# A change to a kernel

A Trainium2 kernel in raw Bass. Each change is traced through the code before it is run; then its result is given, and at the end why.

## The inputs

From the reference program:

~~~python
D_MODEL = 1024
BATCH = 1
SEQ = 1024
DEPTH = 1
D_MIX = D_MODEL
NSA_HEADS = 8
NSA_KV_HEADS = 2
NSA_HEAD_DIM = 64
NSA_WIDTH = NSA_HEADS * NSA_HEAD_DIM
NSA_KV_WIDTH = NSA_KV_HEADS * NSA_HEAD_DIM
CMP_LEN = 32
CMP_STRIDE = 16
CMP_HIDDEN = 2 * NSA_HEAD_DIM
SLC_BLOCK = 64
SLC_TOPN = 16
WINDOW = 512
Q_BLOCK = 128
HG_HEADS = 4
HG_KEY_DIM = 128
HG_VAL_DIM = 128
HG_WIDTH = HG_HEADS * HG_VAL_DIM
HG_CHUNK = 64
ROPE_THETA = 500000.0
ROT_DIM = NSA_HEAD_DIM // 4
D_FF = 4 * D_MODEL
EPS = 1e-6
NEG = -1e30
IN_SPLITS = (NSA_WIDTH, NSA_KV_WIDTH, NSA_KV_WIDTH, NSA_KV_WIDTH, NSA_KV_WIDTH,
             NSA_KV_WIDTH, NSA_KV_WIDTH, NSA_HEADS * 3,
             HG_HEADS * HG_KEY_DIM, HG_HEADS * HG_KEY_DIM, HG_WIDTH, HG_WIDTH)
D_IN = sum(IN_SPLITS)
kernel_name = 'hymba_nsa_hgrn2_block'
_drawn_inputs = setup_inputs
def setup_inputs(seed: int = 0) -> dict:
    key = jax.random.key(seed)
    ks = jax.random.split(key, 18)
    f32 = jnp.float32
    def w(k, shape, fan_in):
        return jax.random.normal(k, shape, f32) * fan_in ** -0.5
    def gain(k, shape):
        return 1.0 + 0.02 * jax.random.normal(k, shape, f32)
    L = DEPTH
    return {
        'x': jax.random.normal(ks[0], (BATCH, SEQ, D_MODEL), f32),
        'attn_norm': gain(ks[1], (L, D_MODEL)),
        'w_in': w(ks[2], (L, D_MODEL, D_IN), D_MODEL),
        'q_norm': gain(ks[3], (L, NSA_HEAD_DIM)),
        'k_norm': gain(ks[4], (L, NSA_HEAD_DIM)),
        'cmp_pe_k': 0.02 * jax.random.normal(ks[5], (L, CMP_LEN, NSA_HEAD_DIM), f32),
        'cmp_w1_k': w(ks[6], (L, CMP_LEN * NSA_HEAD_DIM, CMP_HIDDEN), CMP_LEN * NSA_HEAD_DIM),
        'cmp_w2_k': w(ks[7], (L, CMP_HIDDEN, NSA_HEAD_DIM), CMP_HIDDEN),
        'cmp_pe_v': 0.02 * jax.random.normal(ks[8], (L, CMP_LEN, NSA_HEAD_DIM), f32),
        'cmp_w1_v': w(ks[9], (L, CMP_LEN * NSA_HEAD_DIM, CMP_HIDDEN), CMP_LEN * NSA_HEAD_DIM),
        'cmp_w2_v': w(ks[10], (L, CMP_HIDDEN, NSA_HEAD_DIM), CMP_HIDDEN),
        'nsa_out_norm': gain(ks[11], (L, NSA_WIDTH)),
        'hgrn_lb': 0.5 * jax.random.normal(ks[12], (L + 1, HG_HEADS * HG_KEY_DIM), f32),
        'hgrn_out_norm': gain(ks[13], (L, HG_VAL_DIM)),
        'w_out': w(ks[14], (L, D_MIX, D_MODEL), D_MIX),
        'mlp_norm': gain(ks[15], (L, D_MODEL)),
        'w_mlp_in': w(ks[16], (L, D_MODEL, D_FF), D_MODEL),
        'w_mlp_out': w(ks[17], (L, D_FF, D_MODEL), D_FF),
    }
def setup_inputs(seed=0):
    import zlib
    import numpy as np
    out = dict(_drawn_inputs(seed))
    spreads = {}
    factors = {'attn_norm': 3.052,
     'q_norm': 7.249,
     'k_norm': 8.0,
     'cmp_pe_k': 47.903,
     'nsa_out_norm': 36.96,
     'hgrn_out_norm': 7.829,
     'mlp_norm': 11.148,
     'cmp_pe_v': 8.0}
    for name, (base, spread) in spreads.items():
        noise = np.random.default_rng([zlib.crc32(name.encode()), seed]).standard_normal(out[name].shape)
        drawn = base * np.exp(spread * noise) if base else spread * noise
        out[name] = __import__('jax').numpy.asarray(drawn.astype(out[name].dtype))
    for name, factor in factors.items():
        out[name] = (out[name] * factor).astype(out[name].dtype)
    return out
~~~

## The kernel

This version passes the check below. Parts that the changes do not touch are left out, as marked.

~~~python
import numpy as np
import concourse.bass as bass
from concourse import mybir
F32 = mybir.dt.float32
F32R = mybir.dt.float32r
BF16 = mybir.dt.bfloat16
I32 = mybir.dt.int32
ALU = mybir.AluOpType
ACT = mybir.ActivationFunctionType
AX = mybir.AxisListType.X
P = 128
S = 1024
D = 1024
NT = S // P
KC = D // P
NH, NG, DK = 8, 2, 64
HPG = NH // NG
CMP_LEN, CMP_STRIDE = 32, 16
NCMP = (S - CMP_LEN) // CMP_STRIDE + 1
NCP = NCMP + 1
CMP_STEPS = CMP_LEN // 2
WIN_T = 512 // P
HH = 4
FF = 4096
BW = 512
EPS = 1e-6
NEG = -1e30
Q0, KC0, VC0, KS0, VS0, KW0, VW0, GT0 = 0, 512, 640, 768, 896, 1024, 1152, 1280
NSAW = 1304
HQ0, HI0 = NSAW, NSAW + 1024
NHEADCOL = KW0 // DK + NG
TAIL = NSAW - 2 * BW
LEVELS = [64, 32, 16, 8, 4, 2, 1]
NF = FF // BW
def as_bf16(a):
    return np.ascontiguousarray((a.view(np.uint32) >> 16).astype(np.uint16))
def constants():
    pos = np.arange(S, dtype=np.float32)
    inv = (np.float32(500000.0) ** (-np.arange(0, 16, 2, dtype=np.float32) / np.float32(16))).astype(np.float32)
    ang = (pos[:, None] * inv[None, :]).astype(np.float32)
    rope = np.concatenate([np.cos(ang), np.sin(ang)], axis=1).astype(np.float32)
    i = np.arange(P)
    eye = np.eye(P, dtype=np.float32)
    masks = np.zeros((P, 3 * P), np.float32)
    masks[:, 0:P] = eye
    masks[:, P:2 * P] = np.where(i[None, :] <= i[:, None], 0.0, NEG)
    masks[:, 2 * P:] = np.where(i[None, :] > i[:, None], 0.0, NEG)
    t = (np.arange(NT)[:, None] * P + i[None, :])
    end = np.arange(NCP) * CMP_STRIDE + CMP_LEN - 1
    ok = (end[None, None, :] <= t[:, :, None]) & (np.arange(NCP) < NCMP)[None, None, :]
    cmask = np.where(ok, 0.0, NEG).transpose(1, 0, 2).reshape(P, NT * NCP).astype(np.float32)
    valid = (t >= CMP_LEN - 1).T.astype(np.float32)
    tree = np.zeros((P, (len(LEVELS) + 1) * P), np.int32)
    for n, b in enumerate(LEVELS):
        same = (i[:, None] // (2 * b)) == (i[None, :] // (2 * b))
        tree[:, n * P:(n + 1) * P] = same & (i[:, None] % (2 * b) < b) & (i[None, :] % (2 * b) >= b)
    tree[:, len(LEVELS) * P:] = np.eye(P)
    return {"c_rope": rope, "c_eye": eye, "c_masks": as_bf16(masks), "c_cmask": as_bf16(cmask),
            "c_valid": np.ascontiguousarray(valid), "c_tree": tree}
class Steps:
    def __init__(self, sem):
        self.sem, self.base, self.n = sem, 0, 0
    def mark(self, ins):
        self.n += 1
        return ins.then_inc(self.sem, 1)
    def now(self):
        return self.base + self.n
    def wait(self, eng):
        eng.wait_ge(self.sem, self.now())
    def enter(self, trip, per):
        self.start, self.per = self.base + self.n, per
        self.base, self.n = trip * per + self.start, 0
    def leave(self, trips):
        assert self.n == self.per, (self.n, self.per)
        self.base, self.n = self.start + trips * self.per, 0
# ... lines 76 to 115 left out
    def place(self):
        last = [-1] * S_BANKS
        self.banks, self.before = [], []
        for j, (kind, _, _, tiles) in enumerate(self.items):
            choices = [[b] for b in range(S_BANKS)] if len(tiles) <= 4 else [[b, b + 1] for b in range(S_BANKS - 1)]
            mine = min(choices, key=lambda c: (any(self.output_near(last[b], j) for b in c), max(last[b] for b in c)))
            self.banks.append(mine)
            self.before.append([last[b] for b in mine if last[b] >= 0])
            for b in mine:
                last[b] = j
    def output_near(self, u, j):
        near = u >= 0 and self.items[u][0] == "cmp" and j < u + AHEAD + 3
        return near
    def pair(self, j):
        hh, k = divmod(j, self.per_head)
        return NT * hh + (k - 1) // 2
    def pair_end(self, n):
        return (NT + 1) * (n // NT) + 2 + n % NT
    def _prep(self, hh):
        self.prep[hh] = [len(self.groups), len(self.groups) + 1]
        for half in range(2):
            self.groups.append(dict(item=None, hh=hh, half=half, n=4))
PREP_AT = 9
NEXT_AT = 27
FIRST = 10
PT_SLOTS = 10
P_SLOTS = 4
AHEAD = 3
S_BANKS = 4
T_BANK = 4
O_BANK = 6
D_SLOTS, E_SLOTS, X_SLOTS = 4, 3, 4
A_BANKS = (0, 1, 5, 6)
def program(nc, x, attn_norm, w_in, q_norm, k_norm, cmp_pe_k, cmp_w1_k, cmp_w2_k, cmp_pe_v, cmp_w1_v,
# ... lines 150 to 152 left out
    base = (nc.sbuf_base + 31) // 32 * 32
    def sb(name, shape, dt, offset=None):
        if offset is None:
            n = 2 if dt == BF16 else 4
            for k in shape[1:]:
                n *= k
            n = (n + 31) // 32 * 32
            offset = at["small"]
            at["small"] += n
        return nc.alloc_sbuf_tensor_at(name, list(shape), dt, offset=base + offset)
    HT_H = sb("hT_high", [P, KC, S], F32R, 0)
    HT_L = sb("hT_low", [P, KC, S], F32R, 32768)
    RING = 4
    w_raw = sb("w_raw", [P, RING, BW], F32, 65536)
    w_high = sb("w_high", [P, RING, BW], F32R, 73728)
    w_low = sb("w_low", [P, RING, BW], F32R, 81920)
    NSA_AT, FM_AT, HV_AT = 90112, 131840, 164608
# ... lines 170 to 182 left out
    KS_H = sb("k_high", [P, 2, NG, S], F32R, 0)
    KS_L = sb("k_low", [P, 2, NG, S], F32R, 16384)
    QT = sb("q_stack", [P, 2, S], F32R, 32768)
# ... lines 186 to 202 left out
    hst = sb("hgrn_state", [P, BW], F32, 53248)
    hDe = sb("hgrn_dend", [P, BW], F32, 55296)
    hEe = sb("hgrn_eend", [P, 2, BW], F32, 57344)
    hone = sb("hgrn_reset", [P, 2 * BW], F32, 61440)
    x1 = sb("x1", [P, NT, D], F32, FM_AT)
    row2 = sb("mixed_rows", [P, 2, D], F32, 197376)
    h1_H = sb("hidden_high", [P, 4, S], F32R, NSA_AT)
    h1_L = sb("hidden_low", [P, 4, S], F32R, NSA_AT + 16384)
    relu = sb("relu", [P, 4, BW], F32, HV_AT)
    relu2 = sb("relu_squared", [P, 4, BW], F32, HV_AT + 8192)
    junk2 = sb("squares2", [P, 2, D], F32, HV_AT + 16384)
    gain2 = sb("mlp_gain", [P, D], F32, HV_AT + 24576)
    rope = sb("rope", [P, NT, 16], F32)
    eye = sb("eye", [P, P], F32)
    qg = sb("q_gain", [P, DK], F32)
    kg = sb("k_gain", [P, DK], F32)
    gates = sb("gates", [P, NT, 24], F32)
# ... lines 220 to 236 left out
    ps = nc.alloc_psum_tensor("ps", [P, 8, BW], F32)
    ps_bf = None
    def sem(name):
        return nc.alloc_semaphore(name)
# ... lines 241 to 243 left out
    w_loaded = [sem(f"w_loaded{i}") for i in range(RING)]
    w_highs = sem("w_highs")
    w_split = sem("w_split")
    w_used = sem("w_used")
# ... lines 248 to 315 left out
    res_out = sem("residual_out")
    wo_full = sem("w_out_full")
    sum2_ready = sem("sum2_ready")
    m1_full = sem("hidden_full")
    m1_out = sem("hidden_out")
    sqd = sem("hidden_squared")
    h_high = sem("hidden_high_ready")
    h_low = sem("hidden_low_ready")
    m2_full = sem("mlp_out_full")
    out_sent = sem("out_sent")
    waits_passed = [sem("pool_waits_passed"), sem("dve_waits_passed")]
    NCONST = 12
    def stand_alone(eng):
        eng.sem_inc(waits_passed[eng is nc.vector])
    chunk_no = {"sp": 0, "pool": 0, "pe": 0}
    def load_chunk(eng, n, j, src, width=BW, first=False):
        if not first:
            eng.wait_ge(w_split, n + j - RING + 1)
        eng.dma_start(w_raw[:, j % RING, 0:width], src).then_inc(w_loaded[j % RING], 16)
    def split_chunk(eng, n, n4, j, width=BW, first=False):
        s = j % RING
        eng.wait_ge(w_loaded[s], (n4 + j // RING + 1) * 16)
        if not first:
            eng.wait_ge(w_used, n + j - RING + 1)
        stand_alone(eng)
        eng.tensor_copy(w_high[:, s, 0:width], w_raw[:, s, 0:width]).then_inc(w_highs, 1)
        eng.wait_ge(w_highs, n + j + 1)
        eng.tensor_tensor(w_low[:, s, 0:width], w_raw[:, s, 0:width],
                          w_high[:, s, 0:width].bitcast(F32), ALU.subtract).then_inc(w_split, 1)
    def three_passes(out_ap, a_hl, b_hl, first, last):
        ins = None
        for n, (i, j) in enumerate(((0, 0), (0, 1), (1, 0))):
            ins = nc.tensor.matmul(out_ap, a_hl[i], b_hl[j], start=first and n == 0, stop=last and n == 2)
        return ins
    def chunk_signals(ins, b, k, full):
        if b == 7:
            ins.then_inc(w_used, 1)
        elif k == KC - 1:
            ins.then_inc(full, 1)
    def rows_chunk(pe, n, j, width, full, bank_free=None):
        s, k = j % RING, j % KC
        pe.wait_ge(w_split, n + j + 1)
        for t in range(NT):
            if k == 0 and bank_free is not None:
                bank_free(t)
            a = [h[:, k, t * P:(t + 1) * P] for h in (HT_H, HT_L)]
            b = [w[:, s, 0:width] for w in (w_high, w_low)]
            chunk_signals(three_passes(ps[:, t, 0:width], a, b, k == 0, k == KC - 1), t, k, full)
    def cols_chunk(pe, n, j, full, bank_free=None):
        s, k = j % RING, j % KC
        pe.wait_ge(w_split, n + j + 1)
        for b in range(8):
            c, half = divmod(b, 2)
            if k == 0 and bank_free is not None:
                bank_free(b)
            a = [w[:, s, c * P:(c + 1) * P] for w in (w_high, w_low)]
            r = [h[:, k, half * BW:(half + 1) * BW] for h in (HT_H, HT_L)]
            chunk_signals(three_passes(ps[:, b, :], a, r, k == 0, k == KC - 1), b, k, full)
    def transpose_rows(pe, r, t, src):
        pe.wait_ge(rows_ready, NT * r + t + 1)
        for j in range(2):
            n = 2 * t + j
            if n >= 4:
                pe.wait_ge(rows_low, 16 * r + n - 3)
            for q in range(4):
                c = 4 * j + q
                ins = nc.tensor.transpose(ps[:, n % 4, q * P:(q + 1) * P], src[:, t % 2, c * P:(c + 1) * P], eye[:])
            ins.then_inc(rowsT_done, 1)
    def hT_slice(h, j, t):
        return h[:, 4 * j:4 * j + 4, t * P:(t + 1) * P]
    def bank4(b):
        return ps[:, b, :].rearrange("p (q c) -> p q c", q=4)
    def high_half(act, r, n, j, t):
        act.wait_ge(rowsT_done, 16 * r + n + 1)
        nc.scalar.activation(hT_slice(HT_H, j, t), bank4(n % 4), ACT.Copy).then_inc(rows_high, 1)
    def low_half(dve, r, n, j, t):
        dve.wait_ge(rows_high, 16 * r + n + 1)
        nc.vector.tensor_tensor(hT_slice(HT_L, j, t), bank4(n % 4), hT_slice(HT_H, j, t).bitcast(F32),
                                ALU.subtract).then_inc(rows_low, 1)
    def high_rows(act, r, t):
        for j in range(2):
            high_half(act, r, 2 * t + j, j, t)
    def low_rows(dve, r, t):
        for j in range(2):
            low_half(dve, r, 2 * t + j, j, t)
# ... lines 401 to 404 left out
    def cols_of(a, b):
        return [x[:, a:b] for x in norm_bufs]
    def table_for(act, func):
        act.activation(unused[:], eps[:], func)
    def root_act(act, bufs, width):
        sums, _, log, root = bufs
        n = roots["act"] = roots["act"] + 1
        act.activation(log, sums, ACT.Ln, bias=eps[:, 0:1], scale=1.0 / width).then_inc(logs_ready, 1)
        act.wait_ge(logs_ready, n)
        act.activation(root, log, ACT.Exp, scale=-0.5).then_inc(root_ready, 1)
# ... lines 415 to 429 left out
    CW = NCMP + 2
    hid_all = [ps[:, 5 + kv, 0:NG * CW].rearrange("p (g n) -> p g n", g=NG) for kv in range(2)]
    hid_ps = [h[:, :, 0:NCMP] for h in hid_all]
    def pair_tokens(eng_copy, kv, b):
        for g in range(NG):
            for a in range(2):
                eng_copy(pairs[a * DK:(a + 1) * DK, kv, g, b * BW // 2:(b + 1) * BW // 2],
                         ps[g * DK:(g + 1) * DK, 1 + 2 * kv + b, a:BW:2]).then_inc(tok_pairs[b], 1)
    it = Items()
    def key_stack(tensor, m):
        return tensor[:, m // 4, (m // 2) % 2, (m % 2) * BW:(m % 2 + 1) * BW]
    def stack_half(pe, m, slot, half):
        for q in range(4):
            ins = nc.tensor.transpose(ps[:, T_BANK + m % 2, q * P:(q + 1) * P],
                                      stage[:, slot, 4 * half + q, :, :].rearrange("p a d -> p (a d)"), eye[:])
        ins.then_inc(t_full, 1)
    def scores_view(j):
        w = len(it.items[j][3]) * P
        b = it.banks[j]
        return ps[:, b[0], 0:w] if w <= BW else ps[:, b[0]:b[0] + 2, 0:w // 2]
    def pt_free(eng, m, ib):
        n = it.groups[m]["ptn"] - PT_SLOTS
        if n >= 0:
            old = [u for u in it.groups if u.get("ptn") == n][0]
            eng.wait_ge(pv_done, ib + (old["item"] + 1))
    def tree_halves(ap, b):
        v = ap.rearrange("p (n c) -> p n c", c=2 * b)
        return v[:, :, 0:b], v[:, :, b:2 * b]
    def per_head(ap):
        return ap.rearrange("p (h t) -> p h t", h=HH)
    ngain = nsa[:, 0, KC0:KC0 + BW]
    hgain = nsa[:, 0, KW0:KW0 + P]
    junk_mix = [nsa[:, 5 + i, KC0:KC0 + BW] for i in range(2)]
    w_in0 = w_in[0]
    blocks = [(2 * BW, TAIL), (0, BW), (BW, BW), (HQ0, BW), (HQ0 + BW, BW), (HI0, BW), (HI0 + BW, BW)]
    W_OUT_AT = 8 * len(blocks)
    MLP_AT = W_OUT_AT + 16
    with nc.Block() as block:
        @block.sync
        def _(sp):
            for t in range(NT):
                sp.dma_start(x_in[:, t, :], x[0, t * P:(t + 1) * P, :]).then_inc(x_loaded[t], 16)
            for j in range(KC):
                load_chunk(sp, 0, j, w_in0[j * P:(j + 1) * P, 2 * BW:NSAW], TAIL, first=j < RING)
            for pair, col0 in enumerate((0, HQ0, HI0)):
                if pair == 2:
                    sp.wait_ge(prep_done, 1)
                    for kv, w in enumerate((cmp_w1_k, cmp_w1_v)):
                        sp.dma_start(w1[:, kv, :, :], w[0].rearrange("(s p) h -> p s h", p=P)).then_inc(c2_loaded, 16)
                with sp.Fori(0, 2) as i:
                    n = (i + (1 + 2 * pair)) * KC
                    for j in range(KC):
                        load_chunk(sp, n, j, w_in0[j * P:(j + 1) * P, bass.ds(i * BW + col0, BW)])
            sp.wait_ge(w_used, 8 * len(blocks))
            sp.dma_start(masks[:], c_masks.bitcast(BF16)).then_inc(m_loaded, 16)
            sp.dma_start(cmask[:], c_cmask.bitcast(BF16)).then_inc(m_loaded, 16)
            sp.wait_ge(o_free, 72)
            sp.dma_start(tree[:, :, :].rearrange("p n t -> p (n t)"), c_tree).then_inc(t_loaded, 16)
            sp.dma_start(ngain, nsa_out_norm[0].partition_broadcast(P)).then_inc(g_loaded, 16)
            sp.dma_start(hgain, hgrn_out_norm[0].partition_broadcast(P)).then_inc(g_loaded, 16)
            for blk in range(2):
                for k in range(KC):
                    if blk == 0 and k == RING:
                        sp.wait_ge(st_ready, NT + 1)
                        for t in range(NT):
                            sp.dma_start(x1[:, t, :], x[0, t * P:(t + 1) * P, :]).then_inc(x2_loaded, 16)
                    load_chunk(sp, W_OUT_AT, blk * KC + k, w_out[0, k * P:(k + 1) * P, blk * BW:(blk + 1) * BW])
            sp.wait_ge(rows_ready, 2 * NT)
            sp.dma_start(gain2[:], mlp_norm[0].partition_broadcast(P)).then_inc(g2_loaded, 16)
            with sp.Fori(0, NF) as i:
                for j in range(KC):
                    load_chunk(sp, i * 16 + MLP_AT, j, w_mlp_in[0, j * P:(j + 1) * P, bass.ds(i * BW, BW)])
                for j in range(KC):
                    half, fc = divmod(j, 4)
                    load_chunk(sp, i * 16 + MLP_AT, KC + j,
                               w_mlp_out[0, bass.ds(i * BW + fc * P, P), half * BW:(half + 1) * BW])
            for t in range(NT):
                sp.wait_ge(res_out, 16 * (NF + 1) - NT + t + 1)
                sp.dma_start(out[0, t * P:(t + 1) * P, :], x1[:, t, :]).then_inc(out_sent, 16)
            sp.wait_ge(out_sent, 16 * NT)
        @block.gpsimd
        def _(pool):
            pool.memset(eps[:], EPS).then_inc(pool_set, 1)
            pool.memset(vc[:], 0.0).then_inc(pool_set, 1)
# ... lines 514 to 520 left out
            def stage_head(n, slot, src):
                pool.tensor_copy(stage[:, slot, :, :, :], src.unsqueeze(2).to_broadcast([P, NT, 2, DK])).then_inc(stage_ready, 1)
# ... lines 523 to 541 left out
            for n in range(4):
                f2 = fm[:, 1, 2 * n:2 * n + 2, :, :].rearrange("p c h t -> p (c h t)")
                pool.tensor_scalar(hk[:, 2 * n:2 * n + 2, :].rearrange("p c x -> p (c x)"), f2, -1.0, 1.0,
                                   ALU.mult, ALU.add).then_inc(k_done, 1)
            pool.wait_ge(bc_done, 4)
            with pool.Fori(0, NT) as c:
# ... lines 548 to 563 left out
                pool.wait_ge(eb_ready, c + 1)
                stand_alone(pool)
                pool.tensor_tensor(hQe[:], fm[:, 0, bass.ds(c, 1), :, :].rearrange("p a h t -> p (a h t)"), hEe[:, 0, :],
                                   ALU.mult).then_inc(qe_ready, 1)
            for j in range(16):
                split_chunk(pool, W_OUT_AT, W_OUT_AT // RING, j)
            with pool.Fori(0, NF) as i:
                for j in range(16):
                    split_chunk(pool, i * 16 + MLP_AT, i * 4 + MLP_AT // RING, j)
        @block.scalar
        def _(act):
            for dst, src in ((rope[:, :, :], c_rope.rearrange("(t p) c -> p t c", p=P)), (eye[:], c_eye),
                             (valid[:], c_valid),
                             (gain_row[:], attn_norm[0].partition_broadcast(P)),
                             (qg[:], q_norm[0].partition_broadcast(P)), (kg[:], k_norm[0].partition_broadcast(P)),
# ... lines 579 to 595 left out
            for t in range(4, NT):
                high_rows(act, 0, t)
            def evacuate(b, blk, dst, func=ACT.Copy):
                if b < 7:
                    act.wait_ge(proj_full, blk * 7 + b + 1)
                else:
                    act.wait_ge(w_used, (blk + 1) * KC)
                act.activation(dst, ps[:, b, 0:dst.shape[-1]] if len(dst.shape) == 2 else
                               ps[:, b, :].rearrange("p (c t) -> p c t", t=P), func).then_inc(proj_out, 1)
# ... lines 605 to 609 left out
            for t in range(NT):
                if t >= 2:
                    act.wait_ge(sq_summed, t - 1)
                else:
                    act.wait_ge(proj_out, 24)
                act.activation(sq[:, t % 2, :], nsa[:, t, 0:NHEADCOL * DK], ACT.Square).then_inc(sq_ready, 1)
            act.activation(gates[:, :, :], nsa[:, :, GT0:NSAW], ACT.Sigmoid).then_inc(gates_done, 1)
            act.wait_ge(sq_summed, NT)
# ... lines 618 to 623 left out
            pe_rows = ps[:, 0, 0:2 * CMP_STEPS].rearrange("p (k s) -> p k s", k=2).unsqueeze(2).to_broadcast([P, 2, NG, CMP_STEPS])
            act.activation(pairs[:, :, :, S // 2:], pe_rows, ACT.Copy).then_inc(smallT_out, 1)
            act.activation(lb[:, 0:2, :].rearrange("p a h -> p (a h)"), ps[:, 0, 64:64 + 2 * HH], ACT.Copy).then_inc(smallT_out, 1)
            act.wait_ge(hid_step, 3)
            act.activation(lb[:, 2:4, :], lb[:, 2:4, :], ACT.Exp).then_inc(lb_exp, 1)
# ... lines 629 to 631 left out
            for kv in range(2):
                act.wait_ge(hid_full, kv + 1)
                act.activation(cbias[:, kv:kv + 1], hid_all[kv][:, 0, CW - 1:CW], ACT.Copy).then_inc(cb_ready, 1)
                act.wait_ge(cb_ready, kv + 1)
                if kv:
# ... lines 637 to 639 left out
                if kv == 0:
                    act.activation(kc[:, :, :].rearrange("p g n -> p (g n)"), ps[:, 0, 0:P], ACT.Copy).then_inc(cmp_out, 1)
            act.wait_ge(pool_set, 2)
            for a in range(2):
                act.activation(vc[a * DK:(a + 1) * DK, a, :, :].rearrange("p g d -> p (g d)"),
                               ps[a * DK:(a + 1) * DK, 7, 0:P], ACT.Copy).then_inc(cmp_out, 1)
            for i, func in enumerate((ACT.Copy, ACT.Silu)):
                for t in range(NT):
# ... lines 648 to 654 left out
            def att_act(g, pr):
                i = g * 2 + pr
                tb, ab, ib = i * len(it.groups) + FIRST, i * it.n_act + FIRST, i * len(it.items)
                def prep(hh):
                    for half, m in enumerate(it.prep[hh]):
                        act.wait_ge(t_full, tb + (m + 1))
                        act.activation(QT[:, hh, half * BW:(half + 1) * BW], ps[:, T_BANK + m % 2, :], ACT.Copy).then_inc(t_act, 1)
                def exponentials(j):
# ... lines 663 to 675 left out
                    act.activation(o, sv, ACT.Exp, bias=negmax[:, j:j + 1],
                                   accum_out=rsums[:, hh, t, int(kind == "win"):int(kind == "win") + 1]).then_inc(exp_done, 1)
                table_for(act, ACT.Exp)
                exponentials(0)
                exponentials(1)
                for j in range(len(it.items)):
                    if j in (PREP_AT, NEXT_AT):
                        prep(int(j == PREP_AT))
                    for m in it.of[j]:
                        if it.groups[m]["act"]:
                            act.wait_ge(t_full, tb + (m + 1))
                            pt_free(act, m, ib)
                            n = it.groups[m]["n"] * P
                            act.activation(pT[:, it.groups[m]["pt"], 0:n], ps[:, T_BANK + m % 2, 0:n], ACT.Copy).then_inc(t_act, 1)
                    if j + 2 < len(it.items):
                        exponentials(j + 2)
# ... lines 692 to 698 left out
            for t in range(NT):
                if t >= 2:
                    act.wait_ge(ysum_ready, t - 1)
                act.activation(junk_mix[t % 2], nsa[:, t, 0:BW], ACT.Square, accum_out=ssq[:, t:t + 1]).then_inc(ysum_ready, 1)
            act.wait_ge(ysum_ready, NT)
            root_act(act, cols_of(0, NT), BW)
            with act.Fori(0, NT) as c:
# ... lines 706 to 713 left out
                act.wait_ge(st_ready, c + 1)
                act.activation(hK0[:], hk[:, bass.ds(c, 1), :].rearrange("p a x -> p (a x)"), ACT.Copy).then_inc(k0_ready, 1)
                act.wait_ge(de_ready, c + 1)
                act.activation(hEe[:, 1, :], hDe[:], ACT.Exp).then_inc(ee_ready, 1)
                act.activation(hEe[:, 0, :], bc, ACT.Exp).then_inc(eb_ready, 1)
                act.wait_ge(KT_full, c + 1)
                act.activation(hKT[:], ps[:, 3, :], ACT.Copy).then_inc(KT_ready, 1)
                act.wait_ge(st_full, c + 1)
                act.activation(hv[:, 0, bass.ds(c, 1), :].rearrange("p a x -> p (a x)"), ps[:, 2, :], ACT.Copy)\
# ... lines 723 to 739 left out
            for half in range(2):
                for t in range(NT):
                    n = NT * half + t
                    act.wait_ge(res_out, n + 1)
                    if n >= 2:
                        act.wait_ge(sum2_ready, n - 1)
                    act.activation(junk2[:, t % 2, 0:BW], x1[:, t, half * BW:(half + 1) * BW], ACT.Square,
                                   accum_out=ssq2[:, half, t:t + 1]).then_inc(sum2_ready, 1)
            act.wait_ge(sums_ready, NT + 1)
            root_act(act, cols_of(48, 48 + NT), D)
            for t in range(NT):
                high_rows(act, 2, t)
            with act.Fori(0, NF) as i:
                def high(b):
                    act.wait_ge(sqd, i * 8 + (b + 1))
                    c, half = divmod(b, 2)
                    act.activation(h1_H[:, c, half * BW:(half + 1) * BW], relu2[:, b % 4, :], ACT.Copy).then_inc(h_high, 1)
                for b in range(8):
                    if b < 7:
                        act.wait_ge(m1_full, i * 7 + (b + 1))
                    else:
                        act.wait_ge(w_used, i * 16 + (MLP_AT + KC))
                    act.activation(relu[:, b % 4, :], ps[:, b, :], ACT.Relu).then_inc(m1_out, 1)
                    if b:
                        high(b - 1)
                high(7)
        @block.vector
        def _(dve):
            dve.wait_ge(c_loaded, 16 * NCONST)
            def rows(t):
                if t >= 2:
                    dve.wait_ge(rowsT_done, 2 * (t - 1))
                dve.scalar_tensor_tensor(row[:, t % 2, :], x_in[:, t, :], rstd[:, t:t + 1], gain_row[:],
                                         ALU.mult, ALU.mult).then_inc(rows_ready, 1)
# ... lines 774 to 780 left out
            for t in range(NT):
                dve.wait_ge(sq_ready, t + 1)
                dve.tensor_reduce(hsum[:, t, 0:NHEADCOL],
                                  sq[:, t % 2, :].rearrange("p (h d) -> p h d", d=DK), AX, ALU.add).then_inc(sq_summed, 1)
            st = Steps(prep_step)
            st.mark(dve.tensor_scalar(qg[:], qg[:], DK ** -0.5, None, ALU.mult))
# ... lines 787 to 863 left out
                def prep(hh):
                    for half, m in enumerate(it.prep[hh]):
                        dve.wait_ge(t_act, ab + it.groups[m]["act_after"])
                        q = QT[DK:P, hh, half * BW:(half + 1) * BW]
                        dve.tensor_tensor(q, ps[DK:P, T_BANK + m % 2, :], q.bitcast(F32), ALU.subtract).then_inc(t_dve, 1)
# ... lines 869 to 954 left out
            with dve.Fori(0, NT) as c:
# ... lines 956 to 959 left out
                def merge(u):
                    dve.wait_ge(A_full, c * 8 + (u + 1))
                    if u:
                        dve.wait_ge(A_merged, c * 8 + u)
                    stand_alone(dve)
                    dve.copy_predicated(per_head(hA[:]), tree[:, u, :].unsqueeze(1).to_broadcast([P, HH, P]),
                                        per_head(ps[:, A_BANKS[u % len(A_BANKS)], :])).then_inc(A_merged, 1)
# ... lines 967 to 983 left out
                for h in range(HH):
                    cols = slice(h * P, (h + 1) * P)
                    ins = dve.scalar_tensor_tensor(hst[:, cols], hst[:, cols], hEe[:, 0, (h + 1) * P - 1:(h + 1) * P],
                                                   ps[:, 4, cols], ALU.mult, ALU.add)
                    ins.then_inc(st_ready, 1) if h == HH - 1 else sst.mark(ins)
            sst.leave(NT)
            mx.leave(NT)
# ... lines 991 to 1000 left out
            for t in range(NT):
                low_half(dve, 1, NT + t, 1, t)
            def add_banks(full, count, used, half):
                for t in range(NT):
                    if t < 7:
                        dve.wait_ge(full, count + (t + 1))
                    else:
                        dve.wait_ge(w_used, used)
                    xs = x1[:, t, half * BW:(half + 1) * BW]
                    dve.tensor_tensor(xs, ps[:, t, :], xs, ALU.add).then_inc(res_out, 1)
            dve.wait_ge(x2_loaded, 16 * NT)
            for half in range(2):
                add_banks(wo_full, 7 * half, W_OUT_AT + KC * (half + 1), half)
            dve.wait_ge(g2_loaded, 16)
            dve.wait_ge(sum2_ready, 2 * NT)
            dve.tensor_tensor(ssq[:, 48:48 + NT], ssq2[:, 0, :], ssq2[:, 1, :], ALU.add).then_inc(sums_ready, 1)
            root_dve(dve, cols_of(48, 48 + NT), D)
            for t in range(NT):
# ... lines 1019 to 1021 left out
                    dve.wait_ge(rowsT_done, 32 + 2 * (t - 1))
                dve.scalar_tensor_tensor(row2[:, t % 2, :], x1[:, t, :], rstd[:, 48 + t:49 + t], gain2[:],
                                         ALU.mult, ALU.mult).then_inc(rows_ready, 1)
                if t:
                    low_rows(dve, 2, t - 1)
            low_rows(dve, 2, NT - 1)
            with dve.Fori(0, NF) as i:
                def low(b):
                    dve.wait_ge(h_high, i * 8 + (b + 1))
                    c, half = divmod(b, 2)
                    cols = slice(half * BW, (half + 1) * BW)
                    dve.tensor_tensor(h1_L[:, c, cols], relu2[:, b % 4, :], h1_H[:, c, cols].bitcast(F32), ALU.subtract)\
                        .then_inc(h_low, 1)
                for b in range(8):
                    dve.wait_ge(m1_out, i * 8 + (b + 1))
                    dve.tensor_tensor(relu2[:, b % 4, :], relu[:, b % 4, :], relu[:, b % 4, :], ALU.mult).then_inc(sqd, 1)
                    if b:
                        low(b - 1)
                low(7)
                for half in range(2):
                    add_banks(m2_full, i * 14 + 7 * half, i * 16 + (MLP_AT + KC + 4 * (half + 1)), half)
        @block.tensor
        def _(pe):
            pe.wait_ge(c_loaded, 16 * NCONST)
            for t in range(NT):
                transpose_rows(pe, 0, t, row)
            def compress_pe(pe):
# ... lines 1049 to 1069 left out
                for kv in range(2):
                    pe.wait_ge(hid_ready, kv + 1)
                    h2 = hid2.rearrange("p (g a n) -> p g a n", g=NG, a=2)
                    if kv == 0:
                        nc.tensor.matmul(ps[:, 0, 0:P].rearrange("p (g n) -> p g n", g=NG), w2[:, 0, :, :].rearrange("p a d -> p (a d)"),
                                         h2[:, :, 0, :], start=True, stop=True).then_inc(cmp_full, 1)
                    else:
                        for g in range(NG):
# ... lines 1078 to 1084 left out
            def freed(blk):
                return lambda b: pe.wait_ge(proj_out, (blk - 1) * 8 + (b + 1))
            for pair in range(3):
                if pair == 2:
# ... lines 1089 to 1112 left out
                def bank_free(m):
                    if m < 2:
                        pe.wait_ge(t_act, ab)
                        pe.wait_ge(t_dve, vb)
                        return
                    u = it.groups[m - 2]
                    if u["act"]:
                        pe.wait_ge(t_act, ab + u["act_after"])
                    if u["dve"]:
                        pe.wait_ge(t_dve, vb + u["dve_after"])
                def prep(hh):
                    pe.wait_ge(stage_ready, i * 2 + (7 - hh))
                    for half, m in enumerate(it.prep[hh]):
                        bank_free(m)
                        stack_half(pe, m, hh, half)
# ... lines 1128 to 1165 left out
                def transposes(j):
                    pe.wait_ge(exp_done, ib + (j + 1))
                    for m in it.of[j]:
                        bank_free(m)
                        u = it.groups[m]
                        for q in range(u["n"]):
                            ins = nc.tensor.transpose(ps[:, T_BANK + m % 2, q * P:(q + 1) * P],
                                                      probs[:, j % P_SLOTS, (u["first"] + q) * P:(u["first"] + q + 1) * P], eye[:])
                        ins.then_inc(t_full, 1)
# ... lines 1175 to 1213 left out
            with pe.Fori(0, NT) as c:
                def product(u, lhs, rhs):
                    for h in range(HH):
                        ins = nc.tensor.matmul(ps[:, A_BANKS[u % len(A_BANKS)], h * P:(h + 1) * P], lhs(h), rhs(h),
                                               start=True, stop=True)
                    ins.then_inc(A_full, 1)
# ... lines 1220 to 1259 left out
            for j in range(16):
                rows_chunk(pe, W_OUT_AT, j, BW, wo_full,
                           (lambda b: pe.wait_ge(res_out, b + 1)) if j >= KC else None)
            pe.wait_ge(res_out, 16)
            for t in range(NT):
                transpose_rows(pe, 2, t, row2)
            pe.wait_ge(rows_low, 48)
            with pe.Fori(0, NF) as i:
                n = i * 16 + MLP_AT
                for j in range(KC):
                    cols_chunk(pe, n, j, m1_full, lambda b: pe.wait_ge(res_out, i * 16 + (8 + b + 1)))
                for j in range(KC):
                    half, fc = divmod(j, 4)
                    s_ = (KC + j) % RING
                    pe.wait_ge(w_split, n + (KC + j + 1))
                    if half == 0:
                        pe.wait_ge(h_low, i * 8 + (2 * fc + 2))
                    for t in range(NT):
                        if fc == 0:
                            if half == 0:
                                pe.wait_ge(m1_out, i * 8 + (t + 1))
                            else:
                                pe.wait_ge(res_out, i * 16 + (16 + t + 1))
                        a = [h[:, fc, t * P:(t + 1) * P] for h in (h1_H, h1_L)]
                        r = [w[:, s_, :] for w in (w_high, w_low)]
                        ins = three_passes(ps[:, t, :], a, r, fc == 0, fc == 3)
                        if t == 7:
                            ins.then_inc(w_used, 1)
                        elif fc == 3:
                            ins.then_inc(m2_full, 1)
_INS = ["x", "attn_norm", "w_in", "q_norm", "k_norm", "cmp_pe_k", "cmp_w1_k", "cmp_w2_k", "cmp_pe_v", "cmp_w1_v",
        "cmp_w2_v", "nsa_out_norm", "hgrn_lb", "hgrn_out_norm", "w_out", "mlp_norm", "w_mlp_in", "w_mlp_out"]
def kernel(**inputs):
    import numpy as _np
    import concourse.bacc as _bacc
    from concourse import mybir as _mybir
    from concourse.bass_utils import run_bass_kernel_spmd as _run
    nc = _bacc.Bacc("TRN2", target_bir_lowering=False, num_devices=1)
    arrays, args = {}, []
    data = {name: _np.ascontiguousarray(inputs[name]) for name in _INS}
    data.update(constants())
    for name, a in data.items():
        arrays[f"in_{name}_dram"] = a
        args.append(nc.dram_tensor(f"in_{name}_dram", a.shape, _mybir.dt.from_np(a.dtype), kind="ExternalInput").ap())
    out = nc.dram_tensor("out_0_dram", (1, S, D), _mybir.dt.float32, kind="ExternalOutput").ap()
    program(nc, *args, out)
    r = _run(nc, [arrays], core_ids=[0])
    return r.results[0]["out_0_dram"]
~~~

## The check

Each version is built for the chip and then run in the instruction-level simulator with its race detector on. The run must end, and the outputs must be finite and agree with the reference within bounds. A version can fail by a data race, a semaphore race, a deadlock, NaN or inf, wrong values, a read of memory that it has not written, or a refusal by the build. The simulator fills memory that was never written with NaN and refuses most reads of bytes that still belong to an earlier tile. The race detector takes semaphore waits and drains, with what follows from them, as order. Queue order serves between TensorE's matmuls and transposes, except in the row-tile case below; on another engine it does not order a compute instruction's write after an earlier compute instruction's read, whatever the distance. It also counts as data races, when nothing orders them, two engines on one PSUM bank and 32-partition quadrant, reads included; two matmuls from different row tiles of one tiling mode into one bank and quadrant; and two Pool instructions in which different Q7 cores both read or both write the same 16 partitions, the cores being counted from each operand's start partition. A wait on an engine's compute instruction covers its earlier compute instructions. Most reads of SBUF or PSUM bytes last written under another tensor's name are refused, padding included.

## Change 1, to the kernel above

~~~diff
--- before.py
+++ after.py
@@ -31,7 +31,8 @@
 NHEADCOL = KW0 // DK + NG
 TAIL = NSAW - 2 * BW
 LEVELS = [64, 32, 16, 8, 4, 2, 1]
-NF = FF // BW
+FB = 256
+NFB = FF // FB
 def as_bf16(a):
     return np.ascontiguousarray((a.view(np.uint32) >> 16).astype(np.uint16))
 def constants():
@@ -206,11 +207,13 @@
     hone = sb("hgrn_reset", [P, 2 * BW], F32, 61440)
     x1 = sb("x1", [P, NT, D], F32, FM_AT)
     row2 = sb("mixed_rows", [P, 2, D], F32, 197376)
-    h1_H = sb("hidden_high", [P, 4, S], F32R, NSA_AT)
-    h1_L = sb("hidden_low", [P, 4, S], F32R, NSA_AT + 16384)
+    h1_H = sb("hidden_high", [P, 2, 2, S], F32R, NSA_AT)
+    h1_L = sb("hidden_low", [P, 2, 2, S], F32R, NSA_AT + 16384)
+    w2_high = sb("w2_high", [P, RING, BW], F32R, NSA_AT + 32768)
+    w2_low = sb("w2_low", [P, RING, BW], F32R, HV_AT + 16384)
     relu = sb("relu", [P, 4, BW], F32, HV_AT)
     relu2 = sb("relu_squared", [P, 4, BW], F32, HV_AT + 8192)
-    junk2 = sb("squares2", [P, 2, D], F32, HV_AT + 16384)
+    junk2 = sb("squares2", [P, 2, D], F32, HV_AT)
     gain2 = sb("mlp_gain", [P, D], F32, HV_AT + 24576)
     rope = sb("rope", [P, NT, 16], F32)
     eye = sb("eye", [P, P], F32)
@@ -464,6 +467,12 @@
     blocks = [(2 * BW, TAIL), (0, BW), (BW, BW), (HQ0, BW), (HQ0 + BW, BW), (HI0, BW), (HI0 + BW, BW)]
     W_OUT_AT = 8 * len(blocks)
     MLP_AT = W_OUT_AT + 16
+    def hidden_chunk(i):
+        return MLP_AT + (8 * i - 4 if not isinstance(i, int) or i else 0)
+    def mlp_out_chunk(i):
+        return MLP_AT + 8 + 8 * i
+    def added(i):
+        return 16 + 16 * i
     with nc.Block() as block:
         @block.sync
         def _(sp):
@@ -496,15 +505,27 @@
                     load_chunk(sp, W_OUT_AT, blk * KC + k, w_out[0, k * P:(k + 1) * P, blk * BW:(blk + 1) * BW])
             sp.wait_ge(rows_ready, 2 * NT)
             sp.dma_start(gain2[:], mlp_norm[0].partition_broadcast(P)).then_inc(g2_loaded, 16)
-            with sp.Fori(0, NF) as i:
-                for j in range(KC):
-                    load_chunk(sp, i * 16 + MLP_AT, j, w_mlp_in[0, j * P:(j + 1) * P, bass.ds(i * BW, BW)])
-                for j in range(KC):
-                    half, fc = divmod(j, 4)
-                    load_chunk(sp, i * 16 + MLP_AT, KC + j,
-                               w_mlp_out[0, bass.ds(i * BW + fc * P, P), half * BW:(half + 1) * BW])
+            def load_hidden(i):
+                n = hidden_chunk(i)
+                for j in range(RING):
+                    sp.wait_ge(w_split, n + (j - RING + 1))
+                    sp.dma_start(w_raw[:, j, :].rearrange("p (a c) -> p a c", a=2),
+                                 w_mlp_in[0, 2 * j * P:2 * (j + 1) * P, bass.ds(i * FB, FB)]
+                                 .rearrange("(a p) c -> p a c", p=P)).then_inc(w_loaded[j], 16)
+            def load_mlp_out(i, last=False):
+                n = mlp_out_chunk(i) - (RING if last else 0)
+                for j in range(RING):
+                    half, fc = divmod(j, 2)
+                    sp.wait_ge(w_split, n + (j - RING + 1))
+                    sp.dma_start(w_raw[:, j, :], w_mlp_out[0, bass.ds(i * FB + fc * P, P), half * BW:(half + 1) * BW])\
+                        .then_inc(w_loaded[j], 16)
+            load_hidden(0)
+            with sp.Fori(0, NFB - 1) as i:
+                load_hidden(i + 1)
+                load_mlp_out(i)
+            load_mlp_out(NFB - 1, True)
             for t in range(NT):
-                sp.wait_ge(res_out, 16 * (NF + 1) - NT + t + 1)
+                sp.wait_ge(res_out, added(NFB) - NT + t + 1)
                 sp.dma_start(out[0, t * P:(t + 1) * P, :], x1[:, t, :]).then_inc(out_sent, 16)
             sp.wait_ge(out_sent, 16 * NT)
         @block.gpsimd
@@ -567,9 +588,29 @@
                                    ALU.mult).then_inc(qe_ready, 1)
             for j in range(16):
                 split_chunk(pool, W_OUT_AT, W_OUT_AT // RING, j)
-            with pool.Fori(0, NF) as i:
-                for j in range(16):
-                    split_chunk(pool, i * 16 + MLP_AT, i * 4 + MLP_AT // RING, j)
+            def split_to(high, low, n, n4, j, used):
+                pool.wait_ge(w_loaded[j], (n4 + 1) * 16)
+                if used is not None:
+                    pool.wait_ge(w_used, used + (j + 1))
+                stand_alone(pool)
+                pool.tensor_copy(high[:, j, :], w_raw[:, j, :]).then_inc(w_highs, 1)
+                pool.wait_ge(w_highs, n + (j + 1))
+                pool.tensor_tensor(low[:, j, :], w_raw[:, j, :], high[:, j, :].bitcast(F32), ALU.subtract)\
+                    .then_inc(w_split, 1)
+            M4 = MLP_AT // RING
+            for j in range(RING):
+                split_to(w_high, w_low, hidden_chunk(0), M4, j, MLP_AT - RING)
+            for j in range(RING):
+                split_to(w_high, w_low, hidden_chunk(1), M4 + 1, j, hidden_chunk(0))
+            for j in range(RING):
+                split_to(w2_high, w2_low, mlp_out_chunk(0), M4 + 2, j, None)
+            with pool.Fori(1, NFB - 1) as i:
+                for j in range(RING):
+                    split_to(w_high, w_low, hidden_chunk(i + 1), i * 2 + (M4 + 1), j, hidden_chunk(i))
+                for j in range(RING):
+                    split_to(w2_high, w2_low, mlp_out_chunk(i), i * 2 + (M4 + 2), j, mlp_out_chunk(i - 1))
+            for j in range(RING):
+                split_to(w2_high, w2_low, MLP_AT + 4 + 8 * (NFB - 1), M4 + 2 * NFB - 1, j, mlp_out_chunk(NFB - 2))
         @block.scalar
         def _(act):
             for dst, src in ((rope[:, :, :], c_rope.rearrange("(t p) c -> p t c", p=P)), (eye[:], c_eye),
@@ -749,20 +790,28 @@
             root_act(act, cols_of(48, 48 + NT), D)
             for t in range(NT):
                 high_rows(act, 2, t)
-            with act.Fori(0, NF) as i:
-                def high(b):
-                    act.wait_ge(sqd, i * 8 + (b + 1))
-                    c, half = divmod(b, 2)
-                    act.activation(h1_H[:, c, half * BW:(half + 1) * BW], relu2[:, b % 4, :], ACT.Copy).then_inc(h_high, 1)
-                for b in range(8):
-                    if b < 7:
-                        act.wait_ge(m1_full, i * 7 + (b + 1))
+            def hidden_act(i, par, c):
+                for half in range(2):
+                    b = 2 * c + half
+                    if b < 3:
+                        act.wait_ge(m1_full, i * 3 + (b + 1))
                     else:
-                        act.wait_ge(w_used, i * 16 + (MLP_AT + KC))
-                    act.activation(relu[:, b % 4, :], ps[:, b, :], ACT.Relu).then_inc(m1_out, 1)
-                    if b:
-                        high(b - 1)
-                high(7)
+                        act.wait_ge(w_used, hidden_chunk(i) + RING)
+                    if not isinstance(i, int):
+                        act.wait_ge(sqd, i * 4 + (b - 3))
+                    act.activation(relu[:, b, :], ps[:, b, :], ACT.Relu).then_inc(m1_out, 1)
+                for half in range(2):
+                    b = 2 * c + half
+                    act.wait_ge(m1_out, i * 4 + (b + 1))
+                    act.activation(h1_H[:, par, c, half * BW:(half + 1) * BW], relu[:, b, :], ACT.Square).then_inc(h_high, 1)
+            for c in range(2):
+                hidden_act(0, 0, c)
+            with act.Fori(0, NFB // 2 - 1) as r:
+                for par in range(2):
+                    for c in range(2):
+                        hidden_act(r * 2 + (par + 1), 1 - par, c)
+            for c in range(2):
+                hidden_act(NFB - 1, 1, c)
         @block.vector
         def _(dve):
             dve.wait_ge(c_loaded, 16 * NCONST)
@@ -1025,21 +1074,41 @@
                 if t:
                     low_rows(dve, 2, t - 1)
             low_rows(dve, 2, NT - 1)
-            with dve.Fori(0, NF) as i:
-                def low(b):
-                    dve.wait_ge(h_high, i * 8 + (b + 1))
-                    c, half = divmod(b, 2)
+            def hidden_dve(i, par, c):
+                for half in range(2):
+                    b = 2 * c + half
+                    dve.wait_ge(m1_out, i * 4 + (b + 1))
+                    dve.tensor_tensor(relu2[:, b, :], relu[:, b, :], relu[:, b, :], ALU.mult).then_inc(sqd, 1)
+                for half in range(2):
+                    b = 2 * c + half
                     cols = slice(half * BW, (half + 1) * BW)
-                    dve.tensor_tensor(h1_L[:, c, cols], relu2[:, b % 4, :], h1_H[:, c, cols].bitcast(F32), ALU.subtract)\
+                    dve.wait_ge(sqd, i * 4 + (b + 1))
+                    dve.wait_ge(h_high, i * 4 + (b + 1))
+                    dve.tensor_tensor(h1_L[:, par, c, cols], relu2[:, b, :], h1_H[:, par, c, cols].bitcast(F32), ALU.subtract)\
                         .then_inc(h_low, 1)
-                for b in range(8):
-                    dve.wait_ge(m1_out, i * 8 + (b + 1))
-                    dve.tensor_tensor(relu2[:, b % 4, :], relu[:, b % 4, :], relu[:, b % 4, :], ALU.mult).then_inc(sqd, 1)
-                    if b:
-                        low(b - 1)
-                low(7)
-                for half in range(2):
-                    add_banks(m2_full, i * 14 + 7 * half, i * 16 + (MLP_AT + KC + 4 * (half + 1)), half)
+            def add_group(i, g, last=False):
+                half, tg = divmod(g, 2)
+                for tt in range(4):
+                    if tg == 0 or tt < 3:
+                        dve.wait_ge(m2_full, i * 14 + (7 * half + 4 * tg + tt + 1))
+                    else:
+                        dve.wait_ge(w_used, mlp_out_chunk(i) - (RING if last else 0) + (2 * half + 2))
+                    xs = x1[:, 4 * tg + tt, half * BW:(half + 1) * BW]
+                    dve.tensor_tensor(xs, ps[:, (0 if g == 2 else 4) + tt, :], xs, ALU.add).then_inc(res_out, 1)
+            def block_dve(i, par):
+                hidden_dve(i + 1, 1 - par, 0)
+                add_group(i, 0)
+                hidden_dve(i + 1, 1 - par, 1)
+                for g in range(1, 4):
+                    add_group(i, g)
+            for c in range(2):
+                hidden_dve(0, 0, c)
+            with dve.Fori(0, NFB // 2 - 1) as r:
+                for par in range(2):
+                    block_dve(r * 2 + par, par)
+            block_dve(NFB - 2, 0)
+            for g in range(4):
+                add_group(NFB - 1, g, True)
         @block.tensor
         def _(pe):
             pe.wait_ge(c_loaded, 16 * NCONST)
@@ -1264,29 +1333,66 @@
             for t in range(NT):
                 transpose_rows(pe, 2, t, row2)
             pe.wait_ge(rows_low, 48)
-            with pe.Fori(0, NF) as i:
-                n = i * 16 + MLP_AT
-                for j in range(KC):
-                    cols_chunk(pe, n, j, m1_full, lambda b: pe.wait_ge(res_out, i * 16 + (8 + b + 1)))
-                for j in range(KC):
-                    half, fc = divmod(j, 4)
-                    s_ = (KC + j) % RING
-                    pe.wait_ge(w_split, n + (KC + j + 1))
-                    if half == 0:
-                        pe.wait_ge(h_low, i * 8 + (2 * fc + 2))
-                    for t in range(NT):
-                        if fc == 0:
-                            if half == 0:
-                                pe.wait_ge(m1_out, i * 8 + (t + 1))
-                            else:
-                                pe.wait_ge(res_out, i * 16 + (16 + t + 1))
-                        a = [h[:, fc, t * P:(t + 1) * P] for h in (h1_H, h1_L)]
-                        r = [w[:, s_, :] for w in (w_high, w_low)]
-                        ins = three_passes(ps[:, t, :], a, r, fc == 0, fc == 3)
-                        if t == 7:
+            def hidden_pe(i, c):
+                for j in range(RING):
+                    pe.wait_ge(w_split, hidden_chunk(i) + (j + 1))
+                    for a in range(2):
+                        k = 2 * j + a
+                        lhs = [w[:, j, a * FB + c * P:a * FB + (c + 1) * P] for w in (w_high, w_low)]
+                        for half in range(2):
+                            r_ = [h[:, k, half * BW:(half + 1) * BW] for h in (HT_H, HT_L)]
+                            ins = three_passes(ps[:, 2 * c + half, :], lhs, r_, k == 0, k == KC - 1)
+                            if c == 1 and a == 1 and half == 1:
+                                ins.then_inc(w_used, 1)
+                            elif k == KC - 1:
+                                ins.then_inc(m1_full, 1)
+            def group_pe(i, par, g, last=False):
+                half, tg = divmod(g, 2)
+                n = mlp_out_chunk(i) - (RING if last else 0)
+                for fc in range(2):
+                    j = 2 * half + fc
+                    pe.wait_ge(w_split, n + (j + 1))
+                    pe.wait_ge(h_low, i * 4 + (2 * fc + tg + 1))
+                    rhs = [w[:, j, :] for w in (w2_high, w2_low)]
+                    for tt in range(4):
+                        t = 4 * tg + tt
+                        lhs = [h[:, par, fc, t * P:(t + 1) * P] for h in (h1_H, h1_L)]
+                        ins = three_passes(ps[:, (0 if g == 2 else 4) + tt, :], lhs, rhs, fc == 0, fc == 1)
+                        if tg == 1 and tt == 3:
                             ins.then_inc(w_used, 1)
-                        elif fc == 3:
+                        elif fc == 1:
                             ins.then_inc(m2_full, 1)
+            def block_pe(i, par, first=False, last=False):
+                if not last:
+                    if first:
+                        pe.wait_ge(m1_out, 2)
+                    else:
+                        pe.wait_ge(res_out, added(i) - 4)
+                    hidden_pe(i + 1, 0)
+                pe.wait_ge(res_out, added(i))
+                group_pe(i, par, 0, last)
+                if not last:
+                    if first:
+                        pe.wait_ge(m1_out, 4)
+                    hidden_pe(i + 1, 1)
+                pe.wait_ge(res_out, added(i) + 4)
+                group_pe(i, par, 1, last)
+                if last:
+                    pe.wait_ge(res_out, added(i) - 4)
+                else:
+                    pe.wait_ge(m1_out, i * 4 + 8)
+                group_pe(i, par, 2, last)
+                pe.wait_ge(res_out, added(i) + 8)
+                group_pe(i, par, 3, last)
+            for c in range(2):
+                hidden_pe(0, c)
+            for i in range(2):
+                block_pe(i, i, first=i == 0)
+            with pe.Fori(1, NFB // 2 - 1) as r:
+                for par in range(2):
+                    block_pe(r * 2 + par, par)
+            block_pe(NFB - 2, 0)
+            block_pe(NFB - 1, 1, last=True)
 _INS = ["x", "attn_norm", "w_in", "q_norm", "k_norm", "cmp_pe_k", "cmp_w1_k", "cmp_w2_k", "cmp_pe_v", "cmp_w1_v",
         "cmp_w2_v", "nsa_out_norm", "hgrn_lb", "hgrn_out_norm", "w_out", "mlp_norm", "w_mlp_in", "w_mlp_out"]
 def kernel(**inputs):
~~~

### Trace

1. Hunks, in the diff's order.
 - Constants: `NF` goes; `FB = 256` and `NFB = 16` come in.
 - Buffers: `h1_H` and `h1_L` become [P,2,2,S], with a parity index. `w2_high` goes to NSA_AT+32768 and `w2_low` to HV_AT+16384. `junk2` moves to HV_AT, where `relu` lies.
 - Helpers: `hidden_chunk`, `mlp_out_chunk`, `added`.
 - SP: loads in the order hid0, then hid(i+1) and out(i), then out15; new final `res_out` wait.
 - Pool: `split_to` into two rings.
 - ACT: `hidden_act`; Relu, then Square from `relu`.
 - DVE: `hidden_dve`, `add_group`, `block_dve`.
 - PE: `hidden_pe` (banks 0-3), `group_pe` (banks 4-7, or 0-3 for g=2), `block_pe`.

2. Bytes. `h1_H` takes 2·2·1024·4 = 16384, as before. `w2_high` occupies 122880..131072, and FM_AT is 131840. `w2_low` occupies HV_AT+16384..+24576, ending where `gain2` starts. `junk2` takes 8192 bytes, exactly `relu`'s, and `relu2` starts after it. No two live buffers overlap except `junk2` and `relu`.

3. Can `relu` overwrite `junk2` unordered? Both are ACT writes. `act.wait_ge(sums_ready, NT + 1)` follows DVE's `sum2_ready, 2 * NT` wait, so every Square into `junk2` is complete before the first Relu. Each `relu` slot is written before it is read.

4. Does `junk2` at HV_AT hit live HGRN data? ACT waits `res_out, n + 1`. That DVE increment comes after all the round-1 `low_half` calls on DVE, which wait on ACT's `rows_high`, which waits on PE's transposes. The producers of those rows lie partly in left-out lines, but the mixed rows are all transposed by then.

5. Does Pool write `w2_high` over nsa bytes early, with `used` None? Just before, the hid1 splits wait for `w_used` 73..76. Those are PE's hid0 products, issued after `rows_low, 48`. The old users of that area are finished.

6. Chunk numbers, MLP_AT = 72: hid0 72-75, hid1 76-79, out0 80-83, hid2 84-87, out1 88-91, ..., hid15 188-191, out14 192-195, out15 196-199. `hidden_chunk` treats only integer 0 specially; integers 1, 2 and 15 give 76, 84 and 188. A loop expression takes the 8i-4 arm, and no loop passes it a zero: SP's loop and ACT's loop start at 1, while Pool's i starts at 1.

7. Pool load counts, M4 = 18. hid0 waits 19·16, hid1 20·16, out0 21·16. At i=1, hid2 uses i·2+19 = 21 (84/4) and out1 uses 22 (88/4). At i=14, hid15 uses 47 = 188/4 and out14 48 = 192/4. The last uses 18+31 = 49 = 196/4. SP refills slot j only after `w_split` n+j-3, so one load per slot is in flight.

8. Does `w_used` count in chunk order? PE increments 4 in `hidden_pe(i,1)`, 2 in g1 and 2 in g3. hid0 gives 76, hid1 80, g1 of block 0 82, g3 84, hid2 88, out1 92. Block 14 reaches 192, then 196; block 15 reaches 200. This is the order of step 6. A hidden slot is signalled in the c=1 pass, after c=0 has used it. Slots 0 and 1 of w2 end in g1, slots 2 and 3 in g3. So Pool's rewrites wait for the last reader; the Trainium skill's TensorE page says matmuls complete in program order.

9. m1_full: three per block; the fourth signal is `w_used` at `hidden_chunk(i) + RING`: 76, 80, ..., 192. m2_full: 4+3+4+3 = 14, and DVE's `7 * half + 4 * tg + tt + 1` matches. The eighth tile of each half waits +2 or +4 on `w_used`: 82 and 84 in block 0, 198 and 200 in block 15.

10. Banks, middle block i. hidden(i+1,0) takes banks 0,1, last read as g2 of block i-1; `added(i) - 4` equals added(i-1)+12, the end of that g2. g0 takes 4-7 after `added(i)`. hidden(i+1,1) takes 2,3, freed by the same count. g1 waits `added(i) + 4`, g2 waits `m1_out` 4i+8 (all four Relus of block i+1), and g3 waits `added(i) + 8`. In block 0, the `m1_out` waits of 2 and 4 stand in for the g2 that never ran, and res_out 16 frees 4-7. In the last block everything is behind `added(15)`. Concurrent readers always sit on another bank.

11. Suspicion: `if not isinstance(i, int)` drops the `sqd` wait for i = 15 as well as for 0. May Relu of block 15 overwrite `relu` while DVE still squares block 14? Relu waits on m1_full 46, from hidden(15,0) in `block_pe(14)`, behind `res_out` 16+224-4 = 236. That count is g2 of block 13, and `block_dve(13)` runs both `hidden_dve(14, ...)` calls before g1. A wait on an engine's compute instruction covers its earlier compute instructions, so `pe.wait_ge(res_out, added(i) - 4)` closes it.

12. ACT's own reads: Square reads `relu[b]` and a later Relu rewrites it, which queue order does not cover. Squares 0,1 precede Relus 2,3, and `act.wait_ge(m1_out, i * 4 + (b + 1))` for b=2,3 covers them before Relu 0 of the next block. Squares 2,3 are covered by the next block's waits for b=0,1 before its Relu 2.

13. The same for `relu2` on DVE: low 0,1 precede squares 2,3, whose own `sqd` waits follow; low 2,3 are covered by the next block's `sqd` waits for b=0,1. ACT no longer reads `relu2`, so it needs no wait for that read. The subtraction waits on both `sqd` and `h_high`.

14. `h1` reuse by parity: block i rewrites the parity of i-2. ACT starts it after m1_full of hidden(i), which PE issues after g3 of i-2; DVE follows through `m1_out`. Parities: i=1 gives 1, i=2 gives 0, i=15 gives 1, matching `block_pe`. Groups wait `h_low` 4i+2fc+tg+1, the order of b=2c+half, and token tiles 4tg.. lie in half tg.

15. Cycles? PE block i does hid(i+1,0), g0, hid(i+1,1), g1-g3. DVE does hid(i+1,0), g0, hid(i+1,1), g1-g3 behind it. Pool supplies hid(i+1), out(i), hid(i+2); the last needs only hidden(i+1,1), and out(i+1) needs g1 and g3 of i. No engine waits on something behind its own wait.

16. x1: group 0 of block i+1 is behind PE's `added(i+1)` wait, so earlier adds are complete. SP's last waits run from 265 to 272, the halves-1 adds for t=0..7, and 16+256 = 272 in total.

17. Values: chunk j holds K tiles 2j and 2j+1 side by side, and PE reads `a * FB + c * P` with k=2j+a. h1_H is the Square result and h1_L the DVE square minus it, so the pair sums to relu². Square and Relu are ordinary ScalarE functions with an SBUF F32R output, as Copy had. Operands stay at 128 by 512, and Pool touches only SBUF.

18. Weighing: no fault was found. What remains is the builder's handling of `8 * i` with the expression on the right, and left-out lines. The riskiest new access is ACT's Relu of block 15 without its `sqd` wait, closed by `pe.wait_ge(res_out, added(i) - 4)`. The forecast is that the version should pass.

Verdict before the run: it passes the check (chance of passing: 84 in 100).

### Result

The version passed the check. It also gave the right result on a Trainium2 chip.

## Why change 1 passed

A near version deadlocked:

~~~text
DeadlockException: Deadlock detected!
simulate(): machine quiescent with 17 timeline(s) still parked — deadlock:
  core 0 I-1290: parked on SemWait { wait: SyncWait { sync_type: semaphore, id: 110, ant_name: Some("w_loaded0"), wait_mode: sem_ge_imm, wait_value: Some(800), wait_reg: None }, receive_overhead_ns: 8 }
  core 0 I-4104: parked on SemWait { wait: SyncWait { sync_type: semaphore, id: 194, ant_name: Some("mlp_out_full"), wait_mode: sem_ge_imm, wait_value: Some(211), wait_reg: None }, receive_overhead_ns: 7 }
[cut]
~~~

From that version to this one:

~~~diff
--- before.py
+++ after.py
@@ -513,6 +513,6 @@
                                  w_mlp_in[0, 2 * j * P:2 * (j + 1) * P, bass.ds(i * FB, FB)]
                                  .rearrange("(a p) c -> p a c", p=P)).then_inc(w_loaded[j], 16)
-            def load_mlp_out(i):
-                n = mlp_out_chunk(i)
+            def load_mlp_out(i, last=False):
+                n = mlp_out_chunk(i) - (RING if last else 0)
                 for j in range(RING):
                     half, fc = divmod(j, 2)
@@ -524,5 +524,5 @@
                 load_hidden(i + 1)
                 load_mlp_out(i)
-            load_mlp_out(NFB - 1)
+            load_mlp_out(NFB - 1, True)
             for t in range(NT):
                 sp.wait_ge(res_out, added(NFB) - NT + t + 1)
~~~

The riskiest place is the last chunk group. Loads run hid0 (72-75), then hid(i+1), out(i) for i = 0 to 14, then out15. No hid16 follows, so out15 holds chunks 196-199, four fewer than `mlp_out_chunk(15)`, which is 72+8+120 = 200. SP's `n = mlp_out_chunk(i) - (RING if last else 0)` gives 196, and its waits `w_split, n + (j - RING + 1)` are 193 to 196. Pool reaches 196 with out14's splits, so out15 can load.

The near version lacked the subtraction in SP's loader. Its first wait was `w_split` ≥ 197, while only 196 splits can precede that load. SP could not issue it. Pool parked on `w_loaded0` ≥ 800: `split_to` waits (n4+1)·16 with n4 = 18+2·16-1 = 49, so 50·16. DVE parked on `mlp_out_full` ≥ 211 = 15·14+1, the first add of block 15. Both values are in the message. SP's and PE's waits are cut from it, so SP as the head of the chain follows from the code.

The rule comes from the code: a wait must not ask for increments that come only after it. PE and DVE already carry the same `- (RING if last else 0)`, and Pool writes the start as `MLP_AT + 4 + 8 * (NFB - 1)`, also 196.

The trace in hindsight. Steps 6 and 7 decided it: out15 as 196-199, and a refill after `w_split` n+j-3. Neither quoted SP's `- (RING if last else 0)`, which makes n 196 there, so the line the near version lacked was used unproved.

Step 6 is false in "SP's loop and ACT's loop start at 1": they are `sp.Fori(0, NFB - 1)` and `act.Fori(0, NFB // 2 - 1)`; only the arguments, `i + 1` and `r * 2 + (par + 1)`, start at 1. Step 17 is false in giving Relu an F32R output: `relu` is declared F32, as before, and only Square writes an F32R tensor, `h1_H`; nothing in the result depends on it.

The other recounted numbers agree: 236 in step 11, 198 and 200 in step 9, 272 in step 16. Step 4 rested partly on left-out lines. The pass settles, for the simulator, the doubt about `8 * i`; the chip run settles the result there.

To carry over. When a software-pipelined loop is peeled, recompute the chunk start of the final group for each engine separately, because a group missing from the order shifts that start and a loader using the loop formula waits for splits that come only after its own load.
